# A change to a kernel

A Trainium2 kernel in raw Bass. Each change is traced through the code before it is run; then its result is given, and at the end why.

## The inputs

From the reference program:

~~~python
D_MODEL = 1024
BATCH = 1
SEQ = 256
DEPTH = 2
CHUNK = 64
N_A = DEPTH // 2
N_B = DEPTH - N_A
N_DENSE = (DEPTH + 1) // 2
N_MOE = DEPTH // 2
GMLP_CHUNK = 128
A_FFN = 6 * D_MODEL
A_HALF = A_FFN // 2
A_GROUPS = 8
A_GROUP_DIM = A_HALF // A_GROUPS
B_HEAD_DIM = 64
B_HEADS = D_MODEL // B_HEAD_DIM
Q_BLOCK = 128
D_FF = ((8 * D_MODEL // 3 + 255) // 256) * 256
N_EXPERTS = 8
TOP_K = 2
D_EXPERT = 7 * D_MODEL // 2
RMS_EPS = 1e-6
NEG_INF = -1e30
DEPTH_2 = 1
MIX_WIDTH = D_MODEL
ATT_HEADS = 8
ATT_HEAD_DIM = 64
ATT_W = ATT_HEADS * ATT_HEAD_DIM
ROPE_DIM = ATT_HEAD_DIM // 4
ROPE_THETA = 500000.0
MOBA_BLOCK = 256
MOBA_TOPK = 3
Q_BLOCK_2 = 64
MLSTM_HEADS = 4
MLSTM_QK_DIM = 64
MLSTM_V_DIM = 128
ML_QK_W = MLSTM_HEADS * MLSTM_QK_DIM
ML_V_W = MLSTM_HEADS * MLSTM_V_DIM
MLSTM_CHUNK = 64
D_FF_2 = 4 * D_MODEL
EPS = 1e-6
IN_SPLITS = (ATT_W, ATT_W, ATT_W, ML_QK_W, ML_QK_W, ML_V_W, ML_V_W, MLSTM_HEADS, MLSTM_HEADS)
_drawn_inputs = setup_inputs
def setup_inputs(seed=0):
    out = dict(first_inputs(seed))
    for name, value in second_inputs(seed + 1).items():
        if name != "x":
            out[name + "_2"] = value
    return out
def setup_inputs(seed=0):
    import zlib
    import numpy as np
    out = dict(_drawn_inputs(seed))
    spreads = {}
    factors = {'kv_norm_g': 8.0,
     'kv_b_f': 2.775,
     'k_norm_g': 2.831,
     'b_norm_g': 3.402,
     'q_norm_g': 8.0,
     'b_igate_2': 64.0,
     'g_mlstm_out_2': 66.917,
     'g_mix_post_2': 54.525,
     'g_mlp_pre_2': 55.826,
     'g_mlp_post_2': 84.64,
     'm_norm_g': 4.067}
    for name, (base, spread) in spreads.items():
        noise = np.random.default_rng([zlib.crc32(name.encode()), seed]).standard_normal(out[name].shape)
        drawn = base * np.exp(spread * noise) if base else spread * noise
        out[name] = __import__('jax').numpy.asarray(drawn.astype(out[name].dtype))
    for name, factor in factors.items():
        out[name] = (out[name] * factor).astype(out[name].dtype)
    return out
~~~

## The kernel

This version passes the check below. Parts that the changes do not touch are left out, as marked.

~~~python
from contextlib import ExitStack
import math
import numpy as np
import concourse.bass as bass
from concourse import mybir
ALU = mybir.AluOpType
ACT = mybir.ActivationFunctionType
F32 = mybir.dt.float32
I32 = mybir.dt.int32
U32 = mybir.dt.uint32
F32R = mybir.dt.float32r
AX_X = mybir.AxisListType.X
P = 128
S = 256
NT = S // P
D = 1024
KD = D // P
BANK = 512
SLAB = KD * BANK
# ... lines 20 to 37 left out
E = 8
# ... lines 39 to 56 left out
UNITS_OF = [(kind, s, part) for kind, s in ORDER for part in range(UP_PARTS if kind == "up" else DOWN_PARTS)]
UNIT = SLAB // 2
UNITS = len(UNITS_OF)
# ... lines 60 to 62 left out
LEAD = 2
# ... lines 64 to 76 left out
    at = 16 * s + 4 * q + kk
# ... lines 78 to 132 left out
        self.eng, self.sem, self.n, self.offset = eng, sem, 0, 0
# ... lines 134 to 137 left out
def build(nc, t, out):
    with ExitStack() as ctx:
        def sb(name, shape, dt=F32):
            return ctx.enter_context(nc.sbuf_tensor(name, shape, dt))
        def sem(name):
            return ctx.enter_context(nc.semaphore(name))
        arena_at = -(-nc.sbuf_base // 32) * 32
        ctx.enter_context(nc.sbuf_tensor("arena", [P, SLOTS * SLAB + NT * ROW + 32 * S + KD * S + 8], F32))
# ... lines 146 to 150 left out
        e_arrived = [place(half_ring, b * half_ring, f"e_arrived{b}", F32) for b in range(2)]
        e_low = [place(half_ring, b * half_ring, f"e_low{b}", F32R) for b in range(2)]
# ... lines 153 to 168 left out
        ident = sb("ident", [P, P])
# ... lines 170 to 190 left out
        G = [ctx.enter_context(nc.psum_tensor(f"G{i}", [P, BANK], F32)) for i in range(4)]
        SM = [ctx.enter_context(nc.psum_tensor(f"SM{i}", [P, BANK], F32)) for i in range(2)]
        T = [ctx.enter_context(nc.psum_tensor(f"T{i}", [P, BANK], F32)) for i in range(2)]
# ... lines 194 to 199 left out
        xT_lo = xT_lo_all[:, :].rearrange("p (k s) -> p k s", s=S)
# ... lines 201 to 246 left out
        h_ready = sem("h_ready")
# ... lines 248 to 288 left out
        def columns_phase(name):
            ph = Phase(name)
            ph.full, ph.done, ph.half_used = sem(f"{name}_full"), sem(f"{name}_done"), sem(f"{name}_half_used")
# ... lines 292 to 303 left out
        split_copied = sem("split_copied")
# ... lines 305 to 307 left out
        def consumed(eng, n):
# ... lines 309 to 315 left out
            elif u % 2:
                eng.wait_ge(ph.full, 2 * (u // 2 + 1))
# ... lines 318 to 393 left out
        class Attention:
            def __init__(self, name):
                self.full = sem(f"{name}_logits_full")
# ... lines 397 to 413 left out
        e_hi = sem("expert_hi")
        e_lo = sem("expert_lo")
# ... lines 416 to 422 left out
        y_lo_ready = sem("y_lo_ready")
# ... lines 424 to 437 left out
        y_hi = work_r[:, 0:D]
        routeT = work_r[:, 1024:1280]
        pick = work_all[:, 1280:1536].rearrange("p (c s) -> p c s", c=NT)
        y_lo = work_r[:, 1536:2560]
# ... lines 442 to 447 left out
        COLS = 2 * E + 1
# ... lines 449 to 467 left out
        b_out = t["b_w_out"][0].rearrange("(s k p) n -> s p k n", p=P, k=2)
        m_in = t["m_w_in"][0].rearrange("e (k p) (b n) -> e p k b n", p=P, b=2)
        m_out = t["m_w_out"][0].rearrange("e (s k p) n -> e s p k n", p=P, k=2)
        w_in2 = t["w_in_2"][0].rearrange("(k p) n -> p k n", p=P)
        w_out2 = t["w_out_2"][0].rearrange("(s k p) n -> s p k n", p=P, k=2)
# ... lines 473 to 478 stand in the diff
            nc.tensor.matmul(SM[1][:, n:2 * n], ones[:, :], x[:, 0, :], start=True, stop=False)
            return nc.tensor.matmul(SM[1][:, n:2 * n], upto[:, :], x[:, 1, :], start=False, stop=True)
        v_squared = sem("v_squared")
        gap_diff = sem("gap_diff")
        def log_sigmoid(dve, V, steps, z, w, dst, ez_ready, ez1_ready, ln_ready, logf_ready, n, z_ready):
# ... lines 484 to 487 left out
            V.scalar_tensor_tensor(out=dst, in0=z, scalar=0.0, in1=w, op0=ALU.min, op1=ALU.subtract).then_inc(logf_ready, 1)
# ... lines 489 to 494 left out
        def e_consumed(eng, it, n):
# ... lines 496 to 498 left out
            elif kind == "up":
                eng.wait_ge(up_full, it * UPS + (s + 1))
            elif n < UNITS - 1:
# ... lines 502 to 504 left out
        def e_raw(n, memory):
            at = n % RAW_E % SLOTS
            return memory[n % RAW_E // SLOTS][:, at * UNIT:(at + 1) * UNIT]
        def e_hi_unit(n):
            at = HI_PLACE[n % UNITS]
            return e_high[:, at * UNIT:(at + 1) * UNIT]
        def e_make_hi(act, it, n):
            act.wait_ge(e_landed[n % RAW_E // 2], it * (64 * (UNITS // RAW_E)) + 64 * (n // RAW_E + 1))
            if n >= max(HI_ROUNDS):
                e_consumed(act, it, max(m for m in range(n) if HI_PLACE[m % UNITS] == HI_PLACE[n % UNITS]))
            elif n >= LEAD:
# ... lines 516 to 525 stand in the diff
            elif p == 0:
                eng.wait_ge(y_full, it * 2)
            else:
                eng.wait_ge(down_used, it * (2 * DOWNS - 1))
        def second_head_copy(copy, mul, g, bank):
            if g < 12:
                dst = hT[0:HD, 2 * g:2 * g + 2, :]
                src = bank[0:HD, :].rearrange("p (h s) -> p h s", h=2)
# ... lines 534 to 536 left out
            return copy(hT[0:2, 2 * g:2 * g + 2, :], bank[0:2, :].rearrange("p (h s) -> p h s", h=2))
        block = ctx.enter_context(nc.Block())
        @block.sync
        def _(sp):
# ... lines 541 to 547 left out
            def load(n):
# ... lines 549 to 554 left out
                elif ph is fu:
# ... lines 556 to 558 left out
                else:
                    src, shift = qk_columns(s) if ph is qk else columns[ph.name]
                    sp.dma_start(at[:, 0:4 * w].rearrange("p (k n) -> p k n", k=4),
                                 src[:, 4 * half:4 * half + 4, shift + s * w:shift + (s + 1) * w]).then_inc(landed, 16)
                if ph is au and half == 0:
# ... lines 564 to 619 left out
            for b in range(4):
                at = slice(b % 2 * BANK, (b % 2 + 1) * BANK)
                sp.wait_ge(h_ready, 20 + b + 1)
# ... lines 623 to 625 left out
        def _(pool):
# ... lines 627 to 671 left out
            nc.gpsimd.memset(y_lo.bitcast(F32), 0.0).then_inc(y_lo_ready, 1)
            nc.gpsimd.memset(routeT.bitcast(F32), 0.0).then_inc(y_lo_ready, 1)
# ... lines 674 to 678 left out
            rounds = pool.value_load(rounds_i[0:1, 0:1], min_val=1, max_val=2)
            with pool.Fori(0, rounds * E) as it:
# ... lines 681 to 685 left out
            pool.wait_ge(pr.full, 2)
# ... lines 687 to 690 left out
        def _(act):
# ... lines 692 to 698 left out
            def odd_turn(tf, tc, g, copy):
                act.wait_ge(tf, g + 1)
                copy(T[1]).then_inc(tc[1], 1)
            def square(c, ready=None, junk=None):
                if ready is not None:
                    act.wait_ge(h_ready, ready)
                nc.scalar.activation(xn[:, c, :] if junk is None else junk, h[:, c, :], ACT.Square, accum_out=ss[:, c:c + 1]).then_inc(squares_ready, 1)
            def high_turn(tf, g, c, gc):
                for j in range(2):
                    act.wait_ge(tf, g + j + 1)
                    at = slice(c * P, (c + 1) * P)
                    if gc is None:
                        ins = nc.scalar.copy(xT_hi[:, 4 * j:4 * j + 4, at], T[j][:, :].rearrange("p (k s) -> p k s", k=4))
# ... lines 712 to 717 stand in the diff
                    make_both(make_high, act, after, 0)
                for c in range(NT):
                    high_turn(tf, base + 2 * c, c, gc)
                    square(c, ready + 2 * c + 2)
                    take_root(1)
            def scaled_high(c):
                for j in range(2):
                    act.wait_ge(scaled_ready, 2 * c + j + 1)
                    at = slice(c * P, (c + 1) * P)
                    nc.scalar.copy(xT_hi[:, 4 * j:4 * j + 4, at], x_scaled[:, 4 * j:4 * j + 4, at]).then_inc(split_copied, 1)
            base = 0
            act.wait_ge(consts_ready, 1)
            nc.scalar.mul(root[:, 0:1], ident[:, 0:1], 1.0)
# ... lines 731 to 739 left out
            def spatial_copies():
                act.wait_ge(turned, base + 2)
                for j in range(2):
                    nc.scalar.copy(wsT[:, j * BANK:(j + 1) * BANK], T[j][:, :]).then_inc(turned_copied[j], 1)
            def high_norm_copies(tf, base, gc):
                for j in range(4):
                    act.wait_ge(tf, base + j + 1)
                    if gc is None:
                        nc.scalar.copy(xT_hi_all[:, 2 * j * S:2 * (j + 1) * S], T[j % 2][:, :]).then_inc(split_copied, 1)
                        continue
                    for k in (2 * j, 2 * j + 1):
                        ins = nc.scalar.mul(xT_hi[:, k, :], T[j % 2][:, (k % 2) * S:(k % 2 + 1) * S], gains[:, gc + k:gc + k + 1])
                    ins.then_inc(split_copied, 1)
            def gelu_v(s, c):
                act.wait_ge(av.full, 2 * s + c + 1)
# ... lines 755 to 765 left out
            def hidden_high(tf, g, s, par, per, to=None):
                act.wait_ge(tf, g + 1)
                nc.scalar.copy((to or hT_hi)[:, s * per:(s + 1) * per, par * P:(par + 1) * P],
                               T[par][:, 0:per * P].rearrange("p (k s) -> p k s", k=per)).then_inc(split_copied, 1)
# ... lines 770 to 772 left out
            for s in range(au.slabs):
# ... lines 774 to 777 left out
                for c in range(NT):
                    n = 2 * s + c
                    act.wait_ge(au.full, n + 1)
# ... lines 781 to 789 left out
            def silu(s, c):
                n = 2 * s + c
                act.wait_ge(fu.full, n + 1)
# ... lines 793 to 815 left out
            def qk_copy(s, c):
                n = 2 * s + c
                what, half = QKVG[s], QKVG[:s].count(QKVG[s])
                act.wait_ge(qk.full, n + 1)
# ... lines 820 to 842 left out
            def step(u):
                w = u - 2
                if 0 <= w < 2 * HEADS:
# ... lines 846 to 850 left out
                    nc.scalar.copy(turned_p[:, w % 4, 0:nk], T[g % 2][:, 0:nk]).then_inc(turned_copied[g % 2], 1)
# ... lines 852 to 875 left out
            def gated_high(j):
                act.wait_ge(turned, base + j + 1)
                nc.scalar.copy(hT_hi[:, 2 * j:2 * j + 2, :], T[j % 2][:, :].rearrange("p (k s) -> p k s", k=2)).then_inc(split_copied, 1)
# ... lines 879 to 916 left out
            rounds = act.value_load(rounds_i[0:1, 0:1], min_val=1, max_val=2)
            with act.Fori(0, rounds * E) as it:
# ... lines 919 to 934 left out
                for b in range(2):
                    act.wait_ge(y_full, it * 2 + b + 1)
                    nc.scalar.copy(y_hi[:, b * BANK:(b + 1) * BANK], SM[b][:, :]).then_inc(y_hi_ready, 1)
# ... lines 938 to 942 left out
            def pr_copy(s, c):
                act.wait_ge(pr.full, 2 * s + c + 1)
# ... lines 945 to 952 left out
            def turn2_copies(at):
                what = TURNS2_AT.get(at - 1, ("",))
                if what[0] == "h":
# ... lines 956 to 959 left out
                    second_head_copy(nc.scalar.copy, nc.scalar.mul, what[2], T[g % 2]).then_inc(turned2_copied[g % 2], 1)
                elif what[0] == "att":
                    g = TURN2_NO[what]
                    act.wait_ge(turned2, pr_base + g + 1)
                    nc.scalar.copy(hT_hi[:, 0:4, what[1] * P:(what[1] + 1) * P],
                                   T[g % 2][:, :].rearrange("p (k s) -> p k s", k=4)).then_inc(split_copied, 1)
            def step2(u):
                w = u - 2
                if 0 <= w < UNITS2:
# ... lines 969 to 972 left out
                    nc.scalar.copy(turned_p[:, w % 4, 0:nk], T[g % 2][:, 0:nk]).then_inc(turned2_copied[g % 2], 1)
# ... lines 974 to 1009 left out
            def mixed_high(c):
# ... lines 1011 to 1015 left out
                ins.then_inc(split_copied, 1)
            def post_norm_squares(full, c):
                for b in (2 * c, 2 * c + 1):
                    act.wait_ge(down_full, full + b + 1)
# ... lines 1020 to 1040 left out
            def relu(s, c):
                n = 2 * s + c
                act.wait_ge(mu.full, n + 1)
# ... lines 1044 to 1061 left out
        def _(pe):
            def turn(tf, tc, g, blocks):
                if not isinstance(g, int) or g >= 2:
                    pe.wait_ge(tc[par(g)], half(g))
                at = 0
                for src in blocks:
                    k = src.shape[-1]
                    ins = nc.tensor.transpose(T[par(g)][0:k, at:at + P], src, ident[:, :])
                    at += P
                ins.then_inc(tf, 1)
# ... lines 1072 to 1084 left out
            def tile_turns(tf, tc, base, c, ready=None):
                for j in range(2):
                    if ready is not None:
                        pe.wait_ge(h_ready, ready + 2 * c + j + 1)
# ... lines 1089 to 1097 left out
            def split_ready(n):
                if early(n):
                    pe.wait_ge(e_lo, rounds * (E * UNITS) + (n - MOE_AFTER + 1))
                else:
                    pe.wait_ge(dense_lo, split_count(n))
            def split_first(ph, tc, base, other_tile, late=0):
                for c in range(NT):
                    for part in range(2):
# ... lines 1106 to 1115 left out
                        if part:
                            ins.then_inc(ph.full, 1)
# ... lines 1118 to 1121 left out
            def split_use(ph, s, between=None):
                for part in range(2):
# ... lines 1124 to 1126 left out
                    for c in range(NT):
# ... lines 1128 to 1135 left out
                        if part:
                            ins.then_inc(ph.full, 1)
# ... lines 1138 to 1181 left out
            def keep_busy(bank, n):
                for _ in range(n):
                    nc.tensor.transpose(bank[:, 0:P], ident[:, :], ident[:, :])
            pe.wait_ge(consts_ready, 1)
            pe.wait_ge(first_rows_landed, 16)
            nc.tensor.transpose(SM[0][:, 0:KD], gain_rows[0:KD, :], ident[0:KD, 0:KD]).then_inc(gains_turned, 1)
# ... lines 1188 to 1197 left out
            def first_slab():
                for part in range(2):
# ... lines 1200 to 1206 left out
                    ins.then_inc(av.full if part else raw_used, 1)
                    if part == 0:
                        second_tile()
                for part in range(2):
# ... lines 1211 to 1218 left out
                    ins.then_inc(av.full if part else av.half_used, 1)
# ... lines 1220 to 1225 left out
            nc.tensor.transpose(SM[0][:, 0:74], gain_rows[:, :], ident[0:74, 0:74]).then_inc(gains_turned, 1)
# ... lines 1227 to 1293 left out
            def step(u):
                if u < 2 * HEADS:
# ... lines 1296 to 1301 left out
                    nc.tensor.matmul(G[2 + u % 2][:, 0:nk], hT[0:AUG, HEADS + hd, q * P:(q + 1) * P], hT[0:AUG, hd, 0:nk],
                                     start=True, stop=True).then_inc(att1.full, 1)
# ... lines 1304 to 1325 left out
            for s in range(qk.slabs):
                for q in range(4):
# ... lines 1328 to 1335 left out
                    for kk in range(4):
# ... lines 1337 to 1340 left out
                        if kk == 3 and part:
                            ins.then_inc(qk.full, 1)
# ... lines 1343 to 1372 left out
            def router(c):
                for j in range(2):
                    pe.wait_ge(tc[j], base // 2 + c + 1)
                chunks(SM[c][:, 0:E], xT, c, w_router, E).then_inc(logits_full, 1)
            def later_turn(j):
                pe.wait_ge(h_ready, 8 + 2 + j + 1)
                turn(tf, tc, base + 2 + j, [h[:, 1, k * P:(k + 1) * P] for k in range(4 * j, 4 * j + 4)])
            later_turn(0)
            keep_busy(G[1], 4)
# ... lines 1382 to 1384 left out
            keep_busy(T[0], 8)
            base += 4
            pe.wait_ge(sel_ready, 1)
            nc.tensor.matmul(G[0][:, 0:E], upto[:, :], sel[:, 0, :], start=True, stop=True)
            nc.tensor.matmul(G[0][:, E:2 * E], ones[:, :], sel[:, 0, :], start=True, stop=False)
            pe.wait_ge(sel_ready, 2)
            nc.tensor.matmul(G[0][:, E:2 * E], upto[:, :], sel[:, 1, :], start=False, stop=True).then_inc(ranks_full, 1)
            nc.tensor.matmul(G[1][:, 0:E], ones[:, :], sel[:, 0, :], start=True, stop=False)
            nc.tensor.matmul(G[1][:, 0:E], ones[:, :], sel[:, 1, :], start=False, stop=True).then_inc(small_full, 1)
# ... lines 1394 to 1401 left out
            def next_tokens(it):
                pe.wait_ge(pick_ready, it + 2)
                pe.wait_ge(e_turned_lo, it * DOWNS + 2)
                for c in range(NT):
                    ins = nc.tensor.matmul(T[0][:, 0:1], pick[:, c, :], token[:, c:c + 1], start=(c == 0), stop=(c == NT - 1))
                ins.then_inc(index_full, 1)
            def turn_rows(it):
                pe.wait_ge(rows_landed, it * 16 + 16)
                for k in range(KD):
                    ins = nc.tensor.transpose(G[2 + k // 4][:, k % 4 * P:(k % 4 + 1) * P], xn[:, 0, k * P:(k + 1) * P], ident[:, :])
                    if k % 4 == 3:
# ... lines 1413 to 1422 stand in the diff
                    pe.wait_ge(pick_ready, it + 1)
                    blocks = [pick[:, c, :] for c in range(NT)]
                else:
                    if what == 3:
                        pe.wait_ge(index_ready, it + 1)
# ... lines 1428 to 1433 left out
                for n, src in enumerate(blocks):
                    ins = nc.tensor.transpose(T[g % 2][:, n * P:(n + 1) * P], src, ident[:, :])
                ins.then_inc(e_turned, 1)
            keep_busy(T[0], 5)
# ... lines 1438 to 1441 left out
            rounds = pe.value_load(rounds_i[0:1, 0:1], min_val=1, max_val=2)
            with pe.Fori(0, rounds * E) as it:
                for n, (kind, s, part) in enumerate(UNITS_OF):
                    w_hi, w_lo = e_hi_unit(n), e_raw(n, e_low)
                    if kind == "up":
# ... lines 1447 to 1450 left out
                        pe.wait_ge(e_lo, it * UNITS + (n + 1))
                        for kk in range(2):
                            k = 2 * part + kk
                            for b in range(2):
                                at = slice((2 * kk + b) * BANK, (2 * kk + b + 1) * BANK)
# ... lines 1456 to 1458 left out
                        if s == 0 and part == 1:
                            pe.wait_ge(y_lo_ready, it * 2 + 2)
                            scatter(0, scatter_full, SM)
                        if s == 0 and part == 3:
                            pe.wait_ge(scatter_added, it * 4 + 2)
                            scatter(1, scatter_full, SM)
# ... lines 1465 to 1473 left out
                    else:
# ... lines 1475 to 1481 left out
                        pe.wait_ge(e_lo, it * UNITS + (n + 1))
                        for kk in range(2):
                            k = 2 * part + kk
                            for b in range(2):
                                at = slice(kk * D + b * BANK, kk * D + (b + 1) * BANK)
                                ins = three_products(SM[b][:, :], e_hT_hi[:, s % 2, k * P:(k + 1) * P],
                                                     e_hT_lo[:, s % 2, k * P:(k + 1) * P], w_hi[:, at], w_lo[:, at],
                                                     s == 0 and k == 0, final and kk == 1)
                                if final and kk == 1:
# ... lines 1491 to 1503 stand in the diff
            def added_turns2(ready, base, c):
                tile_turns(tf, tc, base, c, ready)
            pr_base = base + 4
            def gate_sums():
                pe.wait_ge(logf_ready, 2)
                running_sums(pe, xn[:, 1, 576:576 + 8].rearrange("p (c n) -> p c n", c=NT), ML_H).then_inc(small_full, 1)
            def turns2_at(at):
                what, *which = TURNS2_AT.get(at, ("",))
                for n in which:
# ... lines 1513 to 1515 left out
                    elif n < 12:
# ... lines 1517 to 1526 left out
                    turn(tf, tc, pr_base + TURN2_NO[what, n], blocks)
            def step2(u):
                if u < UNITS2:
                    hd, q, nk = scores2(u)
                    bank = G[2 + u % 2]
# ... lines 1532 to 1538 left out
                    elif u >= 2:
                        pe.wait_ge(weights_ready, u - 2 * ATT_H - 1)
                    if u < 2 * ATT_H:
                        ins = nc.tensor.matmul(bank[:, 0:nk], hT[0:AUG, hd, q * P:(q + 1) * P], hT[0:AUG, ATT_H + hd, 0:nk],
                                               start=True, stop=True)
                    else:
                        nc.tensor.matmul(bank[:, 0:nk], hT[0:AUG, 24 + hd, q * P:(q + 1) * P], hT[0:AUG, 28 + hd, 0:nk],
                                         start=True, stop=True)
                        ins = nc.tensor.matmul(bank[:, S:S + nk], hT[0:AUG, 16 + hd, q * P:(q + 1) * P], hT[0:AUG, 20 + hd, 0:nk],
                                               start=True, stop=True)
                    ins.then_inc(att2.full, 1)
                w = u - 2
                if 0 <= w < UNITS2:
# ... lines 1552 to 1556 left out
                    turn(tf, tc, pr_base + TURN2_NO["p", w], [weights2(w, nk)[:, k * P:(k + 1) * P] for k in range(nk // P)])
                w = u - 3
                if 0 <= w < UNITS2:
# ... lines 1560 to 1568 left out
                    if w >= 2:
                        pe.wait_ge(att2.out_done, w - 1)
                    width, first = (HD, V2) if w < 2 * ATT_H else (ML_V, MV)
                    for k in range(nk // P):
                        ins = nc.tensor.matmul(SM[w % 2][:, 0:width], turned_p[:, w % 4, k * P:(k + 1) * P],
                                               work[:, k, first + hd * width:first + (hd + 1) * width],
                                               start=(k == 0), stop=(k == nk // P - 1))
                    ins.then_inc(att2.out_full, 1)
            added_turns2(12, base, 0)
            for at in range(OUT_AT):
                s, q, kk = at // 16, at // 4 % 4, at % 4
# ... lines 1580 to 1588 stand in the diff
                k = 4 * part + kk
                ins = three_products(G[c][:, :], xT_hi[:, k, c * P:(c + 1) * P], xT_lo[:, k, c * P:(c + 1) * P],
                                     w_hi[:, kk * BANK:(kk + 1) * BANK], w_lo[:, kk * BANK:(kk + 1) * BANK],
                                     k == 0, k == KD - 1)
                if kk == 3 and part:
                    ins.then_inc(pr.full, 1)
                elif kk == 3 and c:
# ... lines 1596 to 1599 left out
                if at == 3:
                    added_turns2(12, base, 1)
                elif 12 <= at < 16:
# ... lines 1603 to 1605 left out
                elif at == 28:
                    gate_sums()
            def mixed_products(u, c, kk, b):
                n = po.first + u
                k = 2 * u + kk
                at = slice(kk * D + b * BANK, kk * D + (b + 1) * BANK)
# ... lines 1612 to 1619 left out
            def mixed_unit(u, c, banks=range(2)):
                for b in banks:
# ... lines 1622 to 1666 left out
        def _(dve):
# ... lines 1668 to 1671 left out
            def even_turn(tf, tc, g, copy):
                dve.wait_ge(tf, g + 1)
                copy(T[0]).then_inc(tc[0], 1)
# ... lines 1675 to 1692 left out
                steps.then(V.tensor_scalar(near, near, -0.5, 1.5, ALU.mult, ALU.add))
                return V.tensor_tensor(r, r, near, ALU.mult)
            squared = [0]
            def norm_rstd(c):
                squared[0] += 1
# ... lines 1698 to 1716 stand in the diff
                for j in range(4):
                    dve.wait_ge(split_copied, high_parts[0] + j + 1)
                    if gc is None:
                        at = slice(2 * j * S, 2 * (j + 1) * S)
                        ins = V.tensor_tensor(xT_lo_all[:, at], T[j % 2][:, :], xT_hi_all[:, at].bitcast(F32), ALU.subtract)
                    else:
                        for k in (2 * j, 2 * j + 1):
                            ins = V.scalar_tensor_tensor(out=xT_lo[:, k, :], in0=T[j % 2][:, (k % 2) * S:(k % 2 + 1) * S],
                                                         scalar=gains[:, gc + k:gc + k + 1], in1=xT_hi[:, k, :].bitcast(F32),
                                                         op0=ALU.mult, op1=ALU.subtract)
                    ins.then_inc(tc[j % 2], 1)
                high_parts[0] += 4
            def sum_parts(tc, groups):
                for q in range(2):
                    dve.wait_ge(tc[q], groups // 2)
                V.tensor_tensor(xT_sum_all[:, :], xT_hi_all[:, :].bitcast(F32), xT_lo_all[:, :].bitcast(F32), ALU.add
                                ).then_inc(sum_ready, 1)
            def norm(tc, gc, add, after=None, ahead=False):
# ... lines 1735 to 1743 stand in the diff
                low_turn(tc, 1, gc)
                norm_rstd(1)
            def hidden_low(tc, s, par, per, to=None):
                high_parts[0] += 1
                dve.wait_ge(split_copied, high_parts[0])
                at = (slice(s * per, (s + 1) * per), slice(par * P, (par + 1) * P))
                src = T[par][:, 0:per * P].rearrange("p (k s) -> p k s", k=per)
                high = hT_hi[:, at[0], at[1]].bitcast(F32)
                dst = to if to is not None else hT_lo[:, at[0], at[1]]
                V.tensor_tensor(dst, src, high, ALU.subtract).then_inc(tc[par], 1)
# ... lines 1754 to 1756 left out
            def add_down(full, c):
                for b in (2 * c, 2 * c + 1):
                    dve.wait_ge(down_full, full + b + 1)
                    dst = h[:, c, (b % 2) * BANK:(b % 2 + 1) * BANK]
                    V.tensor_tensor(dst, dst, G[b][:, :], ALU.add).then_inc(h_ready, 1)
# ... lines 1762 to 1764 left out
            V.tensor_copy(gains[:, 0:KD], SM[0][:, 0:KD]).then_inc(gains_ready, 1)
            dve.wait_ge(gains_ready, 1)
            def scale_turn(c):
                for j in range(2):
                    dve.wait_ge(tf, 2 * c + j + 1)
                    V.tensor_tensor(x_scaled[:, 4 * j:4 * j + 4, c * P:(c + 1) * P], T[j][:, :].rearrange("p (k s) -> p k s", k=4),
                                    gains[:, 4 * j:4 * j + 4].rearrange("p (k s) -> p k s", s=1).to_broadcast([P, 4, P]),
                                    ALU.mult).then_inc(scaled_ready, 1)
            def scaled_low(c):
                for j in range(2):
                    high_parts[0] += 1
                    dve.wait_ge(split_copied, high_parts[0])
                    at = slice(c * P, (c + 1) * P)
                    V.tensor_tensor(xT_lo[:, 4 * j:4 * j + 4, at], x_scaled[:, 4 * j:4 * j + 4, at],
                                    xT_hi[:, 4 * j:4 * j + 4, at].bitcast(F32), ALU.subtract).then_inc(tc[j], 1)
# ... lines 1780 to 1787 left out
            dve.wait_ge(av.full, 1)
# ... lines 1789 to 1826 left out
            for s in range(au.slabs):
# ... lines 1828 to 1832 left out
                for c in range(NT):
# ... lines 1834 to 1839 left out
                    V.tensor_tensor(mixed, SM[c][:, 0:GDIM], at, ALU.mult).then_inc(mixed_read, 1)
# ... lines 1841 to 1926 left out
            def head_norms(p):
# ... lines 1928 to 1934 left out
                if p == 0:
                    dve.wait_ge(small_full, 2)
                    V.tensor_copy(cum, SM[1][:, 0:2 * HEADS]).then_inc(sums_copied, 1)
# ... lines 1938 to 1957 left out
            def step(u):
                if u < 2 * HEADS:
                    q = u % 2
                    nk = P * (q + 1)
                    dve.wait_ge(att1.full, u + 1)
# ... lines 1963 to 1966 left out
                if 0 <= w < 2 * HEADS:
# ... lines 1968 to 1971 left out
                    V.tensor_scalar(out_of(hd, q), SM[q][:, 0:HD], rinv[:, w:w + 1], 0.5, ALU.mult, ALU.mult).then_inc(att1.out_done, 1)
# ... lines 1973 to 2001 left out
            def gated_low2(j):
                high_parts[0] += 1
                dve.wait_ge(split_copied, high_parts[0])
                V.tensor_tensor(hT_hi[:, HEADS + 2 * j:HEADS + 2 * j + 2, :], T[j % 2][:, :].rearrange("p (k s) -> p k s", k=2),
                                hT_hi[:, 2 * j:2 * j + 2, :].bitcast(F32), ALU.subtract).then_inc(tc[j % 2], 1)
# ... lines 2007 to 2059 left out
            def e_turn(it, p):
# ... lines 2061 to 2063 left out
                V.tensor_tensor(e_hT_lo[:, p % 2, :], T[g % 2][:, :], e_hT_hi[:, p % 2, :].bitcast(F32), ALU.subtract
# ... lines 2065 to 2069 left out
            V.tensor_tensor(gap, top8[:, :, 1], top8[:, :, 0], ALU.subtract).then_inc(gap_diff, 1)
            dve.wait_ge(small_full, 3)
            steps.then(V.tensor_reduce(total, G[1][:, 0:E], AX_X, ALU.max))
            steps.then(V.tensor_scalar(roundsf, total, float(P), 1.0, ALU.is_gt, ALU.add))
            steps.then(V.tensor_copy(rounds_i[:, 0:1], roundsf))
            steps.then(V.tensor_scalar(roundsf, roundsf, float(E), -1.0, ALU.mult, ALU.add))
# ... lines 2076 to 2078 left out
            steps.then(V.tensor_scalar(rank[:, :, E:2 * E], rank[:, :, 0:E], float(-P), None, ALU.add))
# ... lines 2080 to 2083 left out
            steps.then(V.tensor_tensor(g1, g1, g2, ALU.subtract))
            for c in range(NT):
                steps.then(V.tensor_scalar(best[:, c, :], best[:, c, :], g1[:, c:c + 1], None, ALU.mult))
                steps.then(V.scalar_tensor_tensor(out=gate[:, c, 1:E + 1], in0=sel[:, c, :], scalar=g2[:, c:c + 1], in1=best[:, c, :],
                                                  op0=ALU.mult, op1=ALU.add))
            steps.then(V.tensor_copy(gate[:, :, E + 1:2 * E + 1], gate[:, :, 1:E + 1]))
            dve.wait_ge(rounds_ready, 1)
            rounds = dve.value_load(rounds_i[0:1, 0:1], min_val=1, max_val=2)
            with dve.Fori(0, rounds * E) as it:
                for n in range(0, UNITS, 2):
                    kind, s, part = UNITS_OF[n]
                    if (kind, s, part) == ("up", 4, 0):
# ... lines 2096 to 2102 stand in the diff
                    if kind == "up" and s == 0:
                        c = part // 2
                        for b in range(2):
                            dve.wait_ge(scatter_full, it * 4 + 2 * c + b + 1)
                            dst = h[:, c, b * BANK:(b + 1) * BANK]
                            V.scalar_tensor_tensor(out=dst, in0=SM[b][:, :], scalar=gate[:, c, bass.ds(it, 1)], in1=dst,
# ... lines 2109 to 2118 left out
                                        ).then_inc(up_read, 1)
                        if s == 2:
                            dve.wait_ge(e_turned, it * len(TURNS) + TURN_OF["route"] + 1)
                            make_pick(it + 1)
                for b in range(2):
# ... lines 2124 to 2132 stand in the diff
            tf, tc = turned2, turned2_copied
            base = 0
            norm(tc, GC["pre2"], last_added, ahead=True)
            base += 4
            pr_base = base
# ... lines 2138 to 2142 left out
            def gate_sums():
                dve.wait_ge(small_full, 4)
                for c in range(NT):
                    for to, at in ((gi, 0), (z2, ML_H)):
                        ins = V.scalar_tensor_tensor(out=to[:, c, :], in0=SM[0][:, 2 * ML_H * c + at:2 * ML_H * c + at + ML_H],
                                                     scalar=rstd[:, c:c + 1], in1=b_if[:, at:at + ML_H], op0=ALU.mult, op1=ALU.add)
                ins.then_inc(z_ready, 1)
            def gate_columns():
# ... lines 2151 to 2153 left out
                steps.then(V.tensor_copy(bsum, SM[1][:, 0:2 * ML_H]))
                V.tensor_scalar(minus_bsum, bsum, -1.0, None, ALU.mult)
                for c in range(NT):
                    B = bsum[:, ML_H * c:ML_H * (c + 1)].rearrange("p (h e) -> p h e", e=1)
                    V.tensor_copy(two[:, c, 0, :, 0:1], B)
                    ins = V.tensor_tensor(two[:, c, 1, :, 1:2], gi[:, c, :].rearrange("p (h e) -> p h e", e=1), B, ALU.subtract)
# ... lines 2160 to 2174 left out
            def turn2_copies(at):
                what = TURNS2_AT.get(at - 1, ("",))
                if what[0] == "h":
# ... lines 2178 to 2181 left out
                    second_head_copy(V.tensor_copy, lambda o, i_, s_: V.tensor_scalar(o, i_, s_, None, ALU.mult),
                                     what[1], T[g % 2]).then_inc(tc[g % 2], 1)
                elif what[0] == "att":
                    g, c = TURN2_NO[what], what[1]
                    high_parts[0] += 1
                    dve.wait_ge(split_copied, high_parts[0])
                    V.tensor_tensor(mixed_lo[:, 0:4, c * P:(c + 1) * P], T[g % 2][:, :].rearrange("p (k s) -> p k s", k=4),
                                    hT_hi[:, 0:4, c * P:(c + 1) * P].bitcast(F32), ALU.subtract).then_inc(tc[g % 2], 1)
            def step2(u):
                if u < UNITS2:
                    q, nk = scores2(u)[1:]
                    m = u - 2 * ATT_H
                    dve.wait_ge(att2.full, u + 1)
# ... lines 2195 to 2245 left out
            def mixed_low_half(c):
                g = TURN2_NO["hm", c]
                high_parts[0] += 1
                dve.wait_ge(split_copied, high_parts[0])
# ... lines 2250 to 2288 left out
            def post_norm(nth, gain, c):
# ... lines 2290 to 2306 left out
                for b in range(2):
                    dst = h[:, c, b * BANK:(b + 1) * BANK]
                    V.scalar_tensor_tensor(out=dst, in0=xn[:, c, b * BANK:(b + 1) * BANK], scalar=r, in1=dst,
                                           op0=ALU.mult, op1=ALU.add).then_inc(h_ready, 1)
# ... lines 2311 to 2353 left out
~~~

## The check

Each version is built for the chip and then run in the instruction-level simulator with its race detector on. The run must end, and the outputs must be finite and agree with the reference within bounds. A version can fail by a data race, a semaphore race, a deadlock, NaN or inf, wrong values, a read of memory that it has not written, or a refusal by the build. The simulator fills memory that was never written with NaN and refuses most reads of bytes that still belong to an earlier tile.

## Change 1, to the kernel above

~~~diff
--- before.py
+++ after.py
@@ -473,6 +473,8 @@
         w_up2 = t["w_up_2"][0].rearrange("(k p) n -> p k n", p=P)
         w_down2 = t["w_down_2"][0].rearrange("(s k p) n -> s p k n", p=P, k=2)
         last_scatter = sem("last_scatter")
+        chunk_high = sem("chunk_high")
+        chunk_low = sem("chunk_low")
         logits_full = sem("logits_full")
         def running_sums(pe, x, n):
             nc.tensor.matmul(SM[1][:, 0:n], upto[:, :], x[:, 0, :], start=True, stop=True)
@@ -516,10 +518,15 @@
                 act.wait_ge(down_used, it * (2 * DOWNS - 1))
                 act.wait_ge(y_full, it * 2)
             nc.scalar.copy(e_hi_unit(n), e_raw(n, e_arrived)).then_inc(e_hi, 1)
-        def e_make_lo(dve, it, n):
-            dve.wait_ge(e_hi, it * UNITS + (n + 1))
-            nc.vector.tensor_tensor(e_raw(n, e_low), e_raw(n, e_arrived), e_hi_unit(n).bitcast(F32), ALU.subtract
-                                    ).then_inc(e_lo, 1)
+        def e_make_lo(dve, it, n, halves=None):
+            if halves is None or 0 in halves:
+                dve.wait_ge(e_hi, it * UNITS + (n + 1))
+            for i in (0,) if halves is None else halves:
+                at = slice(0, UNIT) if halves is None else slice(i * UNIT // 2, (i + 1) * UNIT // 2)
+                ins = nc.vector.tensor_tensor(e_raw(n, e_low)[:, at], e_raw(n, e_arrived)[:, at], e_hi_unit(n)[:, at].bitcast(F32),
+                                              ALU.subtract)
+            if halves is None or 1 in halves:
+                ins.then_inc(e_lo, 1)
         def expert_hidden_free(eng, it, p):
             if p >= 2:
                 eng.wait_ge(down_used, it * (2 * DOWNS - 1) + 2 * (p - 1))
@@ -712,6 +719,8 @@
                     else:
                         for k in range(4 * j, 4 * j + 4):
                             ins = nc.scalar.mul(xT_hi[:, k, at], T[j][:, k % 4 * P:(k % 4 + 1) * P], gains[:, gc + k:gc + k + 1])
+                            if c == 0 and k < 3:
+                                ins.then_inc(chunk_high, 1)
                     ins.then_inc(split_copied, 1)
             def norm(ready, tf, base, gc, after=None):
                 if after is not None:
@@ -1413,10 +1422,12 @@
                         ins.then_inc(gather_full, 1)
             def scatter(c, full, banks):
                 for b in range(2):
-                    at = slice(b * BANK, (b + 1) * BANK)
-                    nc.tensor.matmul(banks[b][:, :], routeT[:, c * P:(c + 1) * P], y_hi[:, at], start=True, stop=False)
-                    nc.tensor.matmul(banks[b][:, :], routeT[:, c * P:(c + 1) * P], y_lo[:, at], start=False, stop=True
-                                     ).then_inc(full, 1)
+                    scatter_bank(c, b, full, banks[b])
+            def scatter_bank(c, b, full, bank):
+                at = slice(b * BANK, (b + 1) * BANK)
+                nc.tensor.matmul(bank[:, :], routeT[:, c * P:(c + 1) * P], y_hi[:, at], start=True, stop=False)
+                nc.tensor.matmul(bank[:, :], routeT[:, c * P:(c + 1) * P], y_lo[:, at], start=False, stop=True
+                                 ).then_inc(full, 1)
             def e_turn(it, what):
                 g = TURN_OF[what]
                 if what == "route":
@@ -1491,13 +1502,16 @@
                                     ins.then_inc(y_full, 1)
                         if not final:
                             ins.then_inc(down_used, 1)
-            keep_busy(G[1], 14)
+            keep_busy(G[1], 9)
             for b in range(2):
-                pe.wait_ge(y_lo_ready, rounds * (2 * E) + 2)
                 pe.wait_ge(gathered[b], rounds * (2 * E) + 2)
             pe.wait_ge(e_turned_hi, rounds * (E * len(TURNS)))
-            scatter(0, last_scatter, SM)
-            scatter(1, last_scatter, G[2:4])
+            for b in range(2):
+                pe.wait_ge(y_lo_ready, rounds * (2 * E) + (b + 1))
+                for c in range(NT):
+                    scatter_bank(c, b, last_scatter, (G[2 + b] if c else SM[b]))
+                if b == 0:
+                    keep_busy(G[1], 4)
             tf, tc = turned2, turned2_copied
             base = 0
             pe.wait_ge(e_turned_lo, rounds * (E * DOWNS))
@@ -1580,9 +1594,15 @@
                 c, part = q // 2, q % 2
                 n = pr.first + 2 * s + part
                 w_hi, w_lo = high_place(n), low_place(n)
+                if at < 3:
+                    pe.wait_ge(chunk_low, at + 1)
+                elif at == 3:
+                    pe.wait_ge(tc[0], base // 2 + 1)
                 if kk == 0:
                     split_ready(n)
-                    if s == 0:
+                    if at == 0:
+                        pass
+                    elif s == 0:
                         pe.wait_ge(tc[part], base // 2 + c + 1)
                     elif part == 0:
                         pe.wait_ge(pr.done, 2 * (s - 1) + c + 1)
@@ -1698,19 +1718,28 @@
                 dve.wait_ge(squares_ready, squared[0])
                 tile_rstd(c).then_inc(rstd_ready, 1)
                 dve.wait_ge(rstd_ready, squared[0])
-            def low_turn(tc, c, gc):
+            def low_turn(tc, c, gc, between=None):
                 for j in range(2):
+                    if j and between is not None:
+                        between()
                     high_parts[0] += 1
-                    dve.wait_ge(split_copied, high_parts[0])
+                    if gc is None or c or j:
+                        dve.wait_ge(split_copied, high_parts[0])
                     at = slice(c * P, (c + 1) * P)
                     if gc is None:
                         ins = V.tensor_tensor(xT_lo[:, 4 * j:4 * j + 4, at], T[j][:, :].rearrange("p (k s) -> p k s", k=4),
                                               xT_hi[:, 4 * j:4 * j + 4, at].bitcast(F32), ALU.subtract)
                     else:
                         for k in range(4 * j, 4 * j + 4):
+                            if c == 0 and k < 3:
+                                dve.wait_ge(chunk_high, k + 1)
+                            elif c == 0 and k == 3:
+                                dve.wait_ge(split_copied, high_parts[0])
                             ins = V.scalar_tensor_tensor(out=xT_lo[:, k, at], in0=T[j][:, k % 4 * P:(k % 4 + 1) * P],
                                                          scalar=gains[:, gc + k:gc + k + 1], in1=xT_hi[:, k, at].bitcast(F32),
                                                          op0=ALU.mult, op1=ALU.subtract)
+                            if c == 0 and k < 3:
+                                ins.then_inc(chunk_low, 1)
                     ins.then_inc(tc[j], 1)
             high_parts = [0]
             def low_norm_copies(tc, gc):
@@ -1735,9 +1764,7 @@
                 if after is not None:
                     make_both(make_low, dve, after, 0)
                 add(0)
-                if ahead:
-                    add(1)
-                low_turn(tc, 0, gc)
+                low_turn(tc, 0, gc, (lambda: add(1)) if ahead else None)
                 norm_rstd(0)
                 if not ahead:
                     add(1)
@@ -2096,7 +2123,7 @@
                         dve.wait_ge(index_full, it + 1)
                         V.tensor_copy(token_of[:, :], T[0][:, 0:1]).then_inc(index_ready, 1)
                     for ahead in (n + LEAD, n + LEAD + 1):
-                        e_make_lo(dve, it, ahead)
+                        e_make_lo(dve, it, ahead, (0,) if ahead == UNITS + LEAD - 1 else None)
                         if (kind, s, ahead) == ("down", DOWNS - 2, n + LEAD):
                             e_turn(it, DOWNS - 1)
                             gather_copy(it + 1)
@@ -2124,9 +2151,11 @@
                     dve.wait_ge(y_hi_ready, it * 2 + b + 1)
                     at = slice(b * BANK, (b + 1) * BANK)
                     V.tensor_tensor(y_lo[:, at], SM[b][:, :], y_hi[:, at].bitcast(F32), ALU.subtract).then_inc(y_lo_ready, 1)
+                    if b == 0:
+                        e_make_lo(dve, it, UNITS + LEAD - 1, (1,))
             def last_added(c):
                 for b in range(2):
-                    dve.wait_ge(last_scatter, 2 * c + b + 1)
+                    dve.wait_ge(last_scatter, 2 * b + c + 1)
                     dst = h[:, c, b * BANK:(b + 1) * BANK]
                     V.scalar_tensor_tensor(out=dst, in0=(G[2 + b] if c else SM[b])[:, :], scalar=gate[:, c, bass.ds(rounds * E, 1)],
                                            in1=dst, op0=ALU.mult, op1=ALU.add).then_inc(h_ready, 1)
~~~

### Trace

1. The hunks in order:
   - New semaphores `chunk_high` and `chunk_low`.
   - `e_make_lo` gains `halves`, which splits one 2048-column unit into two 1024-column subtracts.
   - ACT `high_turn`: three `chunk_high` increments for c=0, k=0..2.
   - PE `scatter` is factored into `scatter_bank`.
   - PE loop tail: `keep_busy(G[1], 9)`, then the order b outer, c inner, over SM[0], G[2], SM[1], G[3], with `y_lo_ready` waited per b.
   - PE `pr` start: `chunk_low` waits for at<3, and `tc[0]` at 3.
   - DVE `low_turn`: `between`, per-k waits and increments.
   - DVE `norm`: `add(1)` moves inside `low_turn`.
   - DVE expert loop: the last ahead unit does half 0 only. Half 1 runs after `y_lo` bank 0.
   - `last_added` waits for `2 * b + c + 1`.

2. `e_make_lo`, widths. `UNIT = SLAB // 2` = 8*512/2 = 2048. Half 0 is 0:1024 and half 1 is 1024:2048. With `halves=None` the tuple is (0,), the slice is 0:2048, the wait runs and the increment runs, which equals the old code. `e_arrived` and `e_low` are placed at the same offsets, so the subtract is in place. Each element is read and written once, so the split keeps the values.

3. `e_lo` counting. Is the last unit still counted once? The loop steps n by 2, and the last n is UNITS-2. It gives ahead = UNITS and UNITS+1 with LEAD = 2. The second equals `UNITS + LEAD - 1` and does (0,): it waits for `e_hi` and does not increment. The tail call (1,) does not wait and increments once. UNITS increments per trip remain. The increment rides on the half-1 instruction. VectorE is a strict FIFO, so half 0 precedes it. The halves share no bytes.

4. Can the delayed increment deadlock the trip? Half 1 stands behind `dve.wait_ge(y_hi_ready, it * 2 + b + 1)`, which needs `y_full`, which needs PE to finish unit UNITS-1. PE waits there for `e_lo >= it * UNITS + UNITS`. Before the tail, DVE has made units up to index UNITS (by its own numbering), which is a count of it*UNITS + UNITS + 1. That is one more than needed. The held unit is next trip's unit 1, which PE needs only next trip. After the last trip it is the second early dense unit, which `split_ready` waits for as `rounds * (E * UNITS) + (n - MOE_AFTER + 1)`. No cycle forms.

5. Could the high part or raw bytes of that unit be replaced before half 1 reads them? In `e_make_hi` a place is reused after `e_consumed` for the unit that held it. PE consumes the unit only after its `e_lo`, which now follows half 1. The raw refill waits are in lines left out, so nothing is claimed for them beyond that.

6. Final scatter. Let N = rounds*8. `y_lo_ready` has 2 from the memsets and 2 per trip, ending at 2N+2. In the last trip, bank 0's subtract brings 2N+1 and bank 1's brings 2N+2. `rounds * (2 * E) + (b + 1)` gives 2N+1 for b=0 and 2N+2 for b=1. Each follows DVE's wait for `y_hi_ready` of the same bank, so `y_hi` and `y_lo` columns of bank b are written. Both reads of SM[b] are over before PE overwrites SM[b]. `routeT` is covered by the kept `e_turned_hi` wait.

7. G[2] and G[3] are written under c=1. Both `gathered[b]` waits stand before the first scatter. `keep_busy(G[1], 4)` sits between the b groups and writes only G[1]. DVE meanwhile may read SM[0] for `last_added(0)`, and PE's next writes are SM[1] and G[3]. No bank is shared at that moment. The first G[1] burst has the same predecessors as the removed burst of 14, so the shorter one reaches no earlier state of G[1].

8. `last_scatter` order: (b0,c0)=1, (b0,c1)=2, (b1,c0)=3, (b1,c1)=4. `last_added(0)` waits for 1 and 3; `last_added(1)` waits for 2 and 4. Matmuls complete in program order by the TensorE page of the Trainium skill, so each count names its bank. The banks read, SM[b] for c=0 and G[2+b] for c=1, agree.

9. Moving `add(1)`: `add(0)` raises `h_ready` to 13 and 14. PE's `added_turns2(12, base, 0)` waits for 13 and 14. ACT and DVE can then do T[0]. `add(1)` needs scatter counts 2 and 4, issued by PE before those turns. It raises `h_ready` to 15 and 16, which PE needs only at `at == 3`, after products that depend on DVE's j=0 part. DVE reaches `add(1)` after j=0 without needing PE's products. j=1 then waits for split_copied from T[1], whose turn PE issued before product 0. No cycle here.

10. ACT chunks. For c=0, k=0..2 each `nc.scalar.mul` increments `chunk_high`; k=3 carries `split_copied`. DVE waits 1, 2, 3, then `split_copied` at k=3. `high_parts[0]` still grows for j=0, so later values hold. With `gc` None the old wait remains. For j=1 or c=1 the condition `gc is None or c or j` is true and the old wait remains.

11. PE chunks. at=0,1,2 have c=0, part=0, kk=at, so k=at, and they wait for `chunk_low` 1, 2, 3. Each low chunk follows its high chunk. at=3 waits for `tc[0] >= base // 2 + 1`, which is 1 with base 0, incremented after k=3. at=4 has kk=0, part=1 and waits for `tc[1] >= 1`. at=8 has c=1 and waits for `tc[0] >= 2`. `split_ready(n)` remains at at=0. The skipped wait at at=0 is replaced by a later DVE event than anything in the expert loop, so G[0] is free.

12. Are the chunk semaphores used by one norm only? The waits `k + 1` and `at + 1` are absolute. If another norm passed a non-None `gc` through `high_turn` and `low_turn` at c=0, the count would stand at 3, and a later pass would read `xT_hi` and T[0] unordered. `norm` takes `gc` as a parameter and has both branches. The only call printed is `norm(tc, GC["pre2"], last_added, ahead=True)`. The other calls are left out, and `scaled_high` and the router path show other routes for some norms. This stays open, and it is the one real exposure. It would be a data race.

13. The new operands are slices of the same tensors on the engines that used them before. The scatter still starts each bank with `start=True` and closes with `stop=True`, and its two matmuls are adjacent, so no accumulation group is interrupted. No memory is added.

14. Weighing: every printed count, bank and ordering closes. The riskiest new access is PE's read of `xT_lo` chunk k before the tile is finished, closed by `pe.wait_ge(chunk_low, at + 1)` if only the `pre2` norm touches that semaphore. A repeated gained norm would give a data race, but no printed call shows one. The forecast is a pass, with that reservation.

Verdict before the run: it passes the check (chance of passing: 66 in 100).

### Result

The version failed with a data race.

~~~text
PsumBankConflict: PSUM bank conflict (core 0): DVE READ(T0) and the earlier Activation READ(T0) both use PSUM bank 6, partitions 0-31, and nothing orders them: the earlier instruction is Activation instruction #950 and engine DVE is only synchronized with Activation instructions through #947.
Prior Instruction I-3100 : ACT Activation out=[dt.float32r@xT_hi_all_64_set+768:[[2048, 128], [1, 128]]] in=[dt.float32@T0_set+384:[[512, 128], [1, 128]], 0, dt.float32@gains_set+43:[[74, 128], [1, 1]], 0] func=ActivationFunctionType.Identity  update:S[split_copied]++1
Current Instruction I-11290 : DVE TensorScalarPtr wait:S[chunk_high]>=1 out=[dt.float32r@xT_lo_all_57_set:[[2048, 128], [1, 128]]] in=[dt.float32@T0_set:[[512, 128], [1, 128]], dt.float32@gains_set+40:[[74, 128], [1, 1]], dt.float32@xT_hi_all_64_set:[[2048, 128], [1, 128]]] op0=AluOpType.mult reverse0=False op1=AluOpType.subtract reverse1=False apply_transpose=False is_tensor_scalar_addr=False is_scalar_tensor_tensor=True is_tensor_tensor_scan=False negate_second_output=False  update:S[chunk_low]++1
~~~

## Trying a fix

The message reports two readers of one PSUM bank, with DVE ordered behind Activation only through #947. The DVE instruction is chunk k=0 of `low_turn`: `chunk_high` >= 1, T0 from column 0, gain column 40. Activation #950 is chunk k=3 of `high_turn`: T0+384, gain column 43, `split_copied`. The four multiplies are #947 to #950, so `dve.wait_ge(chunk_high, k + 1)` lets DVE read T[0] while ACT still has three chunks of the same bank to read. Disjoint columns do not help: the Trainium skill's PSUM page counts read against read in one bank and quadrant as a collision. The waits for k=1 and k=2 have the same slip. DVE must wait for `split_copied` before its first read of T[0]; `chunk_low` can still hand chunks to PE. `chunk_high` then has no use. Tying `chunk_low` to `between` also narrows the exposure of step 12.

~~~diff
--- before.py
+++ after.py
@@ -474,5 +474,4 @@
         w_down2 = t["w_down_2"][0].rearrange("(s k p) n -> s p k n", p=P, k=2)
         last_scatter = sem("last_scatter")
-        chunk_high = sem("chunk_high")
         chunk_low = sem("chunk_low")
         logits_full = sem("logits_full")
@@ -720,6 +719,4 @@
                         for k in range(4 * j, 4 * j + 4):
                             ins = nc.scalar.mul(xT_hi[:, k, at], T[j][:, k % 4 * P:(k % 4 + 1) * P], gains[:, gc + k:gc + k + 1])
-                            if c == 0 and k < 3:
-                                ins.then_inc(chunk_high, 1)
                     ins.then_inc(split_copied, 1)
             def norm(ready, tf, base, gc, after=None):
@@ -1724,6 +1721,5 @@
                         between()
                     high_parts[0] += 1
-                    if gc is None or c or j:
-                        dve.wait_ge(split_copied, high_parts[0])
+                    dve.wait_ge(split_copied, high_parts[0])
                     at = slice(c * P, (c + 1) * P)
                     if gc is None:
@@ -1732,12 +1728,8 @@
                     else:
                         for k in range(4 * j, 4 * j + 4):
-                            if c == 0 and k < 3:
-                                dve.wait_ge(chunk_high, k + 1)
-                            elif c == 0 and k == 3:
-                                dve.wait_ge(split_copied, high_parts[0])
                             ins = V.scalar_tensor_tensor(out=xT_lo[:, k, at], in0=T[j][:, k % 4 * P:(k % 4 + 1) * P],
                                                          scalar=gains[:, gc + k:gc + k + 1], in1=xT_hi[:, k, at].bitcast(F32),
                                                          op0=ALU.mult, op1=ALU.subtract)
-                            if c == 0 and k < 3:
+                            if between is not None and k < 3:
                                 ins.then_inc(chunk_low, 1)
                     ins.then_inc(tc[j], 1)
~~~

`split_copied` for j=0 rises with the k=3 multiply, behind all four ACT reads of T[0], so every DVE read of that bank is ordered. The three `chunk_low` increments remain, because the `ahead` norm passes `between` for c=0 and k<3 occurs only at j=0. PE therefore still gets its counts 1 to 3. The remaining risk is a second fault hidden by this one, in the reordered scatter or in left-out lines; the printed orderings make a pass likely. Chance of passing: 83 in 100.

The patched version passed the check.

In the patched code the four DVE reads of T[0] at c = 0 wait for all four of ACT's reads, and the run reported no conflict there; the patched version was not run on a chip. The wait restores needed order, so the fault is cured. It gives up the overlap of ACT's high chunks with DVE's low chunks; `chunk_low` still releases PE by chunk. The `between is not None` condition was not run alone, so nothing shows that it was needed.

## Why change 1 failed

The deciding rule is that between two engines PSUM is ordered by bank and quadrant, not by address or by kind of access. A per-chunk signal covers the chunk it names and says nothing of the signaller's later reads in that bank. Before the change `split_copied` rode on k = 3 and DVE waited for it, so Activation had left the bank.

A chip is exposed too: the Trainium skill's PSUM page reports that ScalarE and VectorE reads together on one bank and quadrant raise `PSUM_COLLISION`, at disjoint columns as well, and mostly return wrong data (this kernel not run there).

The trace in hindsight. Step 10 went wrong. It closed on counts, "DVE waits 1, 2, 3, then `split_copied` at k=3", and never asked which bank the remaining Activation reads use. Only its last wait, `split_copied`, leaves none of them pending.

Step 9 had both engines on T[0] and passed on. Step 7 did ask the bank question, but only for the scatter. Step 12 called a repeated gained norm "the one real exposure"; that was false, since a single pass through the chunk waits conflicts. The patched version limits the `chunk_low` increments to the norm that passes `between`, while PE's waits stay absolute; no run showed a fault from a repeated norm.

Step 14's "every printed count, bank and ordering closes" was false. Step 3 leaned on the pipe emptying, which the VectorE page says is no visibility fence; its conclusion was not the fault, and the patched run, which keeps the split halves, reported nothing against it.

To carry over. When a wait on a whole PSUM tile is split into per-chunk waits so that a second engine may start sooner, list the first engine's remaining accesses and check that none uses the bank and quadrant the second engine enters; on trn2 this holds for two reads at disjoint columns too.
